# A change to a kernel

A Trainium2 kernel in raw Bass. Each change is traced through the code before it is run; then its result is given, and at the end why.

## The inputs

From the reference program:

~~~python
D_MODEL = 1024
BATCH = 1
SEQ = 512
DEPTH = 2
CHUNK = 64
EPS = 1e-6
ATT_HEAD_DIM = 64
ATT_Q_HEADS = 8
ATT_KV_HEADS = 2
ATT_GROUP = ATT_Q_HEADS // ATT_KV_HEADS
WINDOW = 128
SGU_BLOCK = 128
SGU_GROUPS = 8
SGU_GROUP_DIM = 64
SGU_WIDTH = SGU_GROUPS * SGU_GROUP_DIM
Q_W = ATT_Q_HEADS * ATT_HEAD_DIM
KV_W = ATT_KV_HEADS * ATT_HEAD_DIM
IN_W = Q_W + 2 * KV_W + 2 * SGU_WIDTH
MIX_W = Q_W + SGU_WIDTH
D_FF = 4 * D_MODEL
kernel_name = "hybrid_swa_sink_alibi_gmlp_block"
_drawn_inputs = setup_inputs
def setup_inputs(seed: int = 0) -> dict:
    key = jax.random.key(seed)
    ks = jax.random.split(key, 12)
    f32 = jnp.float32
    x = jax.random.normal(ks[0], (BATCH, SEQ, D_MODEL), f32)
    norm_mix = 1.0 + 0.05 * jax.random.normal(ks[1], (DEPTH, D_MODEL), f32)
    w_in = jax.random.normal(ks[2], (DEPTH, D_MODEL, IN_W), f32) * D_MODEL ** -0.5
    sinks = 0.5 * jax.random.normal(ks[3], (DEPTH, ATT_Q_HEADS), f32)
    w_s = jax.random.normal(ks[4], (DEPTH, SGU_GROUPS, SGU_BLOCK, SGU_BLOCK), f32) * SGU_BLOCK ** -0.5
    b_s = 1.0 + 0.1 * jax.random.normal(ks[5], (DEPTH, SGU_GROUPS, SGU_BLOCK), f32)
    w_o = jax.random.normal(ks[6], (DEPTH, MIX_W, D_MODEL), f32) * MIX_W ** -0.5
    norm_ffn = 1.0 + 0.05 * jax.random.normal(ks[7], (DEPTH, D_MODEL), f32)
    w_up = jax.random.normal(ks[8], (DEPTH, D_MODEL, D_FF), f32) * D_MODEL ** -0.5
    w_down = jax.random.normal(ks[9], (DEPTH, D_FF, D_MODEL), f32) * D_FF ** -0.5
    norm_final = 1.0 + 0.05 * jax.random.normal(ks[10], (D_MODEL,), f32)
    return {"x": x, "norm_mix": norm_mix, "w_in": w_in, "sinks": sinks,
            "w_s": w_s, "b_s": b_s, "w_o": w_o, "norm_ffn": norm_ffn,
            "w_up": w_up, "w_down": w_down, "norm_final": norm_final}
def setup_inputs(seed=0):
    import zlib
    import numpy as np
    out = dict(_drawn_inputs(seed))
    spreads = {}
    factors = {'sinks': 6.901}
    for name, (base, spread) in spreads.items():
        noise = np.random.default_rng([zlib.crc32(name.encode()), seed]).standard_normal(out[name].shape)
        drawn = base * np.exp(spread * noise) if base else spread * noise
        out[name] = __import__('jax').numpy.asarray(drawn.astype(out[name].dtype))
    for name, factor in factors.items():
        out[name] = (out[name] * factor).astype(out[name].dtype)
    return out
~~~

## The kernel

This version passes the check below. Parts that the changes do not touch are left out, as marked.

~~~python
from contextlib import ExitStack
import concourse.bass as bass
from concourse import mybir
F32 = mybir.dt.float32
F32R = mybir.dt.float32r
ALU = mybir.AluOpType
ACT = mybir.ActivationFunctionType
AX = mybir.AxisListType
P = 128
DEPTH = 2
SEQ = 512
D = 1024
KC = D // P
CHUNK = 64
NCH = SEQ // CHUNK
HD = 64
HQ = 8
NT = SEQ // P
GROUPS = 8
FF = 4 * D
QUARTERS = FF // D
EPS = 1e-6
GELU_C = 0.7978845608028654
# ... lines 24 to 35 stand in the diff
UP_BANKS = ((2, 3, 0, 1), (1, 3, 0, 2))
# ... lines 37 to 57 stand in the diff
def up_pos(q, i):
    return MLP_POS + q * PER_QUARTER + i
def down_pos(q, r, g):
    return MLP_POS + q * PER_QUARTER + KC + 2 * r + g
def wo_pos(h, g):
    return WO_POS + h * 4 + g
# ... lines 64 to 86 stand in the diff
    return len(PRODUCTS[r][2])
ADDS_DOWN = 2 * sum(adds_of(r) for r in range(len(PRODUCTS)))
ADDS = 2 * NT + QUARTERS * ADDS_DOWN
# ... lines 90 to 103 left out
def up_bank(q, i):
    return 2 * UP_BANKS[q % 2][i // 2] + i % 2
def down_bank(q, r, k):
    return 2 * UP_BANKS[q % 2][PRODUCTS[r][1]] + k
def build(nc, x, gains, weights, sinks, ws, bs, alibi, ident_in, out):
    with ExitStack() as ctx:
        def sb(name, shape, dt=F32):
# ... lines 111 to 119 stand in the diff
        gbc = sb("gbc", [P, D])
        ss = sb("ss", [P, NORMS * NT])
        rt = sb("rt", [P, NORMS * NT])
# ... lines 123 to 130 left out
        gsum = sb("gsum", [P, NT, GROUPS])
        gvar = sb("gvar", [P, NT, GROUPS])
        grstd = sb("grstd", [P, NT, GROUPS])
# ... lines 134 to 164 stand in the diff
        const_landed = sem("const_landed")
        gate_landed = sem("gate_landed")
# ... lines 167 to 170 left out
        whi_ready = sem("whi_ready")
        low_by_pool = sem("low_by_pool")
        low_by_dve = sem("low_by_dve")
        w_used = sem("w_used")
# ... lines 175 to 217 left out
        relu_ready = sem("relu_ready")
        hid_ready = sem("hid_ready")
        factors_ready = sem("factors_ready")
        weights_summed = sem("weights_summed")
        hid_hi = sem("hid_hi")
        hid_lo = sem("hid_lo")
        out_ready = sem("out_ready")
        out_stored = sem("out_stored")
        def bank(l, i):
            return banks[i ^ 4 if l % 2 else i]
# ... lines 228 to 233 left out
        def turn_bank(l, i, b):
            return bank(l, 2 * (i % 2) + b)
        def raw_at(slot):
            return raw[:, slot, :] if slot < 4 else rawx[:, slot - 4, :]
# ... lines 238 to 247 stand in the diff
            def load(row, slot):
                sp.dma_start(raw_at(slot), weights[row]).then_inc(raw_landed[slot], 16)
            def load_mix(l, pos):
# ... lines 251 to 280 stand in the diff
                if n:
                    sp.wait_ge(xn_ready, n * NT)
                sp.dma_start(gbc[:, :], gains[n:n + 1, :].broadcast_to([P, D])).then_inc(gain_landed, 16)
            def load_gate(l):
                lo, hi = slice(0, CHUNK), slice(CHUNK, P)
                sp.dma_start(wst[lo, :, :], ws[l][lo, :, :]).then_inc(gate_landed, 16)
                sp.dma_start(wst[hi, :, CHUNK:P], ws[l][hi, :, CHUNK:P]).then_inc(gate_landed, 16)
                for r in range(2):
                    src = bs[l, r].rearrange("(a c) i -> a (c i)", a=1).broadcast_to([HD, 4 * P])
# ... lines 290 to 297 left out
            for l in range(DEPTH):
                for pos in range(2 if l == 0 else 0, MLP_POS):
                    load_mix(l, pos)
                    if pos == K_POS:
                        load_gate(l)
# ... lines 303 to 317 stand in the diff
                for h in range(2 if i == NT - 1 else 1):
                    sp.wait_ge(out_ready, i + h + 1)
                    cols = slice(h * 512, (h + 1) * 512) if i == NT - 1 else slice(0, D)
                    sp.dma_start(out[t][:, cols], xt[:, t, cols]).then_inc(out_stored, 16)
            sp.wait_ge(out_stored, 16 * (NT + 1))
        @block.gpsimd
# ... lines 324 to 334 stand in the diff
                s = n % SLOTS
                if weights_move:
                    pe.matmul(o, hi[:, tokens], wlo[:, s, wc], start=first, stop=False)
# ... lines 338 to 389 left out
            def mixed_tiles(l, after_tile):
                for t in range(NT):
                    for g in range(4):
# ... lines 393 to 399 left out
                        if t == NT - 1:
                            mm.then_inc(w_used, 1)
# ... lines 402 to 409 left out
            def product_banks(l, q, r, k):
                if r in READ_BEFORE:
                    pe.wait_ge(x_added, added_down(l, q, READ_BEFORE[r], k))
                else:
                    pe.wait_ge(relu_ready, (l * QUARTERS + q) * KC + 2 * PRODUCTS[r][1] + k + 1)
            def product(l, q, r):
# ... lines 416 to 423 stand in the diff
                        mm = product_step(l, q, r, j, k)
                        if k == 0 and j == PAIRS - 1:
                            mm.then_inc(tile_done, 1)
                    if j % 2:
                        mm.then_inc(w_used, 1)
            def last_products(l, q, after):
                for k in range(2):
                    for r in (M5, M7):
                        product_banks(l, q, r, k)
                        for j in range(PAIRS):
                            if k == 0 and j % 2 == 0:
                                wait_low(pe, nth(l, down_pos(q, r, j // 2)))
# ... lines 436 to 438 left out
                            if k == 1 and j % 2:
                                mm.then_inc(w_used, 1)
# ... lines 441 to 517 left out
            for l in range(DEPTH):
# ... lines 519 to 571 left out
                early, late = slice(0, HALF), slice(HALF, SEQ)
# ... lines 573 to 576 left out
                for m in range(3):
                    up(l, 0, m, late).then_inc(w_used, 1)
                for q in range(QUARTERS):
                    for i in range(3 if q == 0 else 0, KC):
                        up(l, q, i).then_inc(w_used, 1)
                    for r in (M3, M4, M2, M1, M6):
                        product(l, q, r)
                    if q < QUARTERS - 1:
                        product(l, q, M5)
                        product(l, q, M7)
                    else:
                        last_products(l, q, lambda i: turn(2 * l + 2, i - 1) if i and l < DEPTH - 1 else None)
# ... lines 589 to 601 stand in the diff
            def squares(norm, i):
# ... lines 603 to 607 left out
                elif i < 2:
                    act.wait_ge(x_added, added_down(l - 1, QUARTERS - 1, M6, i))
                else:
                    act.wait_ge(x_added, added_down(l - 1, QUARTERS - 1, M7, i - 2))
# ... lines 612 to 616 left out
            def turned_high(norm, i):
                l, t = norm // 2, order(norm)[i]
                for b in range(2):
                    act.wait_ge(turned, norm * 8 + i * 2 + b + 1)
                    act.copy(xhi[:, 4 * b:4 * b + 4, tok(t)],
                             turn_bank(l, i, b)[:, :].rearrange("p (c k) -> p c k", c=4)).then_inc(xhi_ready, 1)
            act.dma_start(ident[:, :], ident_in).then_inc(ident_landed, 16)
# ... lines 624 to 630 stand in the diff
            squares(0, 0)
# ... lines 632 to 638 left out
            turned_high(0, 2)
# ... lines 640 to 645 stand in the diff
                def gelu_bank(k):
                    return bank(l, 4 + k) if k < 4 else bank(l, (k - 4 + 6) % 4)
                def gelu_square(k):
                    if k < 3:
                        act.wait_ge(gv_done, l * 3 + (k + 1))
                    elif k == 3:
                        act.wait_ge(w_used, nth(l, GV_POS + 3) + 1)
                    else:
                        act.wait_ge(w_used, nth(l, U_POS + k - 4) + 1)
                    if k >= 2:
                        act.wait_ge(gelu_ready, l * 8 + (k - 1))
                    act.activation(pp[:, k % 2, :], gelu_bank(k)[:, :], ACT.Square).then_inc(square_ready, 1)
# ... lines 658 to 674 left out
                def take_values():
                    for nh in range(2):
                        act.wait_ge(vband_filled, l * 2 + (nh + 1))
                        act.copy(vband[:, 4 * nh:4 * nh + 4, :],
                                 bank(l, 4 + nh)[:, :].rearrange("p (n k) -> p n k", n=4)).then_inc(vband_taken, 1)
                def take_turned(ci):
                    c = C_ORDER[ci]
                    for f in range(2 * ci, 2 * ci + 2):
                        act.wait_ge(pt_filled, l * 8 + (f + 1))
                        act.copy(band[:, c, 4 * (f % 2):4 * (f % 2) + 4, :],
                                 bank(l, 4 + (f + 2) % 4)[:, :].rearrange("p (n k) -> p n k", n=4)).then_inc(pt_taken, 1)
                def product_high(pr):
                    act.wait_ge(sgu_ready, l * 4 + (pr + 1))
                    act.copy(ahi[:, 4 + pr, :], sq[:, pr % 2, :]).then_inc(sgu_hi, 1)
                def attended_high(b):
                    act.wait_ge(pv_filled, l * 4 + (b + 1))
                    act.copy(ahi[:, 0:4, tok(b)].rearrange("p t (n q) -> p t n q", n=2),
                             bank(l, 4 + b)[:, :].rearrange("p (n t q) -> p t n q", n=2, t=4)).then_inc(att_hi, 1)
                gelu_square(0)
                gelu_square(1)
# ... lines 695 to 734 stand in the diff
                product_high(1)
# ... lines 736 to 741 left out
                attended_high(1)
# ... lines 743 to 751 stand in the diff
                        if t and norm < NORMS - 1:
                            turned_high(norm, t - 1)
                        squares(norm, t)
                        if t == 2 and first is not None:
                            high(first)
                            high(first + 1)
                    if first is not None:
# ... lines 759 to 793 stand in the diff
        def _(dve):
# ... lines 795 to 807 left out
            def turned_low(norm, i):
                l, t = norm // 2, order(norm)[i]
                for b in range(2):
                    dve.wait_ge(xhi_ready, norm * 8 + i * 2 + b + 1)
                    dve.tensor_tensor(xlo[:, 4 * b:4 * b + 4, tok(t)],
                                      turn_bank(l, i, b)[:, :].rearrange("p (c k) -> p c k", c=4),
# ... lines 814 to 820 stand in the diff
            normed(0, 0)
# ... lines 822 to 829 left out
            dve.wait_ge(const_landed, 16 * 3)
            for l in range(DEPTH):
                def take(pos, dst):
                    dve.wait_ge(w_used, nth(l, pos) + 1)
# ... lines 834 to 849 left out
                def centre(i):
# ... lines 851 to 854 left out
                    dve.scalar_tensor_tensor(
                        by_group(gv[:, t, :]), gsum[:, t, :].rearrange("p (g a) -> p g a", a=1).broadcast_to([P, GROUPS, HD]),
                        -1.0 / HD, by_group(gv[:, t, :]), ALU.mult, ALU.add).then_inc(centred, 1)
# ... lines 858 to 861 left out
                def normed_gates():
# ... lines 863 to 865 left out
                    for t in range(NT):
                        dve.tensor_tensor(by_group(gv[:, t, :]), by_group(gv[:, t, :]),
                                          grstd[:, t, :].rearrange("p (g a) -> p g a", a=1).broadcast_to([P, GROUPS, HD]),
                                          ALU.mult).then_inc(vn_ready, 1)
                def scores(ci):
                    c = C_ORDER[ci]
                    for f in range(2 * ci, 2 * ci + 2):
                        dve.wait_ge(scores_filled, l * 4 + (2 * (f // 4) + f % 2 + 1))
# ... lines 874 to 886 stand in the diff
                    dve.wait_ge(rowmax_ready, l * 4 + (ci + 1))
# ... lines 888 to 891 left out
                    dve.tensor_scalar(sinkarg[:, c, :], negmax[:, c, :], s_col, None, ALU.add).then_inc(sinkarg_ready, 1)
                def normalise(ci):
                    c = C_ORDER[ci]
                    dve.wait_ge(exps_done, l * 4 + (ci + 1))
                    dve.tensor_tensor(dsum[:, c, :], den[:, c, :], sinkexp[:, c, :], ALU.add).then_inc(dsum_ready, 1)
# ... lines 897 to 899 left out
                    dve.tensor_tensor(band[:, c, :, :], band[:, c, :, :],
                                      rden[:, c, :].rearrange("p (n a) -> p n a", a=1).broadcast_to([P, NCH, P]),
                                      ALU.mult).then_inc(probs_ready, 1)
# ... lines 903 to 985 left out
                def add(h, t):
                    if t < NT - 1:
                        dve.wait_ge(tile_done, tiled(l, h, t))
                    else:
                        dve.wait_ge(w_used, nth(l, wo_pos(h, 3)) + 1)
# ... lines 991 to 995 left out
                for t in range(NT):
                    add(1, t)
                    if t:
# ... lines 999 to 1046 stand in the diff
                    else:
                        dve.wait_ge(w_used, nth(l, down_pos(q, r, 1)) + 1)
                    for row, col, sign in PRODUCTS[r][2]:
                        before = [(p, i) for p in range(r) for i, at in enumerate(PRODUCTS[p][2]) if at[:2] == (row, col)]
                        if before:
                            p, i = before[-1]
                            dve.wait_ge(x_added, added_down(l, q, p, k) - adds_of(p) + i + 1)
# ... lines 1054 to 1092 stand in the diff
                        add_product(QUARTERS - 1, M6, i)
                    else:
# ... lines 1095 to 1100 left out
                    else:
                        close(norm, i)
                        t, c = order(norm)[i], norm * NT + i
                        for h in range(2 if i == NT - 1 else 1):
                            cols = slice(h * 512, (h + 1) * 512) if i == NT - 1 else slice(0, D)
                            dve.scalar_tensor_tensor(xt[:, t, cols], xt[:, t, cols], rr[:, c:c + 1], gbc[:, cols],
                                                     ALU.mult, ALU.mult).then_inc(out_ready, 1)
                if l < DEPTH - 1:
                    turned_low(norm, NT - 1)
def kernel(**inputs):
# ... lines 1111 to 1133 left out
    mlp = np.concatenate([up, down], axis=2).reshape(L, -1, P, D)
    stream = np.concatenate([gv_part, tiles(k_cols), tiles(q_cols), tiles(v_cols), tiles(u_cols), wo, mlp],
# ... lines 1136 to 1147 stand in the diff
        "weights_in": stream,
# ... lines 1149 to 1155 stand in the diff
    nc = bacc.Bacc("TRN2", target_bir_lowering=False, num_devices=1)
    ap = {k: nc.dram_tensor(k, v.shape, mybir.dt.from_np(v.dtype), kind="ExternalInput").ap()
# ... lines 1158 to 1163 left out
~~~

## The check

Each version is built for the chip and then run in the instruction-level simulator with its race detector on. The run must end, and the outputs must be finite and agree with the reference within bounds. A version can fail by a data race, a semaphore race, a deadlock, NaN or inf, wrong values, a read of memory that it has not written, or a refusal by the build. The simulator fills memory that was never written with NaN and refuses most reads of bytes that still belong to an earlier tile.

## Change 1, to the kernel above

~~~diff
--- before.py
+++ after.py
@@ -24,12 +24,12 @@
 GELU_A = 0.044715
 LOWEST = -3.4028234663852886e38
 HALF = SEQ // 2
-A12, A11, A22, F1, F2, F5, F6, F7, A21 = range(9)
+A12, A11, A22, F1, F7, F2, F5, F6, A21 = range(9)
 FACTORS = 7
 M3, M4, M2, M1, M6, M5, M7 = range(7)
-PRODUCTS = ((A11, 0, ((0, 1, 1), (1, 1, 1))), (A22, 1, ((0, 0, 1), (1, 0, 1))), (F2, 2, ((1, 0, 1), (1, 1, -1))),
-            (F1, 0, ((0, 0, 1), (1, 1, 1))), (F6, 1, ((1, 1, 1),)), (F5, 2, ((0, 1, 1), (0, 0, -1))),
-            (F7, 0, ((0, 0, 1),)))
+PRODUCTS = ((A11, 0, ((0, 0, 1), (1, 0, 1))), (A22, 1, ((0, 1, 1), (1, 1, 1))), (F2, 2, ((1, 1, 1), (1, 0, -1))),
+            (F1, 0, ((0, 1, 1), (1, 0, 1))), (F6, 1, ((1, 0, 1),)), (F5, 2, ((0, 0, 1), (0, 1, -1))),
+            (F7, 0, ((0, 1, 1),)))
 READ_BEFORE = {M1: M3, M6: M4, M5: M2, M7: M1}
 PAIRS = KC // 2
 UP_ORDER = (0, 4, 1, 5, 2, 6, 3, 7)
@@ -37,21 +37,19 @@
 GV_POS, K_POS, Q_POS, V_POS, U_POS, WO_POS, MLP_POS = 0, 4, 5, 9, 10, 14, 22
 PER_QUARTER = KC + 2 * len(PRODUCTS)
 PER_LAYER = MLP_POS + QUARTERS * PER_QUARTER
-SLOTS = 4
+SLOTS = 5
 WARM = 10
-RAW_SLOTS = 10
+RAW_SLOTS = 8
 B11, B12, B21, B22 = range(4)
-BLOCK_SLOT = (0, 4, 2, 8)
-PRODUCT_SLOT = (6, 2, 0, 0, 4, 8, 6)
-PRODUCT_BLOCK = (None, None, B11, None, None, B22, None)
-SUMS = (M3, M4, M6, M1, M7)
-MIX_LOADS = (5, 5, 6, 6, 0, 0, 0, 0, 0, 0)
-QUARTER_LOADS = (2, 2, 2, 2, 2, 2, 1, 1, 1, 1)
+PRODUCT_SLOT = (0, 2, 4, 4, 0, 6, 2)
+PRODUCT_BLOCKS = ((B11, B21), (B22, B12), (B12,), None, (B11, B12), (B21,), (B22, B21))
+MIX_LOADS = (5, 5, 6, 6, 0, 0, 0, 0)
+QUARTER_LOADS = (4, 4, 4, 4, 1, 1, 1, 1)
+QUARTER_ADDS = 2
 QUARTER_ROWS = 2 * KC
 LAYER_ROWS = MLP_POS + QUARTERS * QUARTER_ROWS
 MIX_PAIRS = ((4, 5), (6, 0), (1, 2), (3, 7))
 C_ORDER = (0, 2, 1, 3)
-LOW_BY_DVE = (0,)
 NORMS = 2 * DEPTH + 1
 def nth(l, pos):
     return l * PER_LAYER + pos
@@ -64,23 +62,37 @@
 def loads(l, slot):
     return l * (MIX_LOADS[slot] + QUARTERS * QUARTER_LOADS[slot])
 def mix_slot(pos):
-    return (2, 3, 0, 1)[pos % 4]
-def source(n):
+    return (pos + 2) % 4
+def block_loads(l, q, r, g):
+    slot = PRODUCT_SLOT[r] + g
+    late = 4 if r in (M6, M7) else 3 if r in (M3, M4) else 1
+    return loads(l, slot) + MIX_LOADS[slot] + q * QUARTER_LOADS[slot] + late
+def block_adds(l, q, r):
+    return (l * QUARTERS + q) * QUARTER_ADDS + (2 if r in (M6, M7) else 1)
+def up_loads(l, q, i):
+    return loads(l, i % 4) + MIX_LOADS[i % 4] + q * QUARTER_LOADS[i % 4] + i // 4 + 1
+def raw_slot(n):
     l, pos = divmod(n, PER_LAYER)
     if pos < MLP_POS:
-        slot = mix_slot(pos)
-        return slot, loads(l, slot) + pos // 4 + 1
+        return mix_slot(pos)
+    i = (pos - MLP_POS) % PER_QUARTER
+    return i % 4 if i < KC else PRODUCT_SLOT[(i - KC) // 2] + i % 2
+def low_by_vector(n):
+    l, pos = divmod(n, PER_LAYER)
+    if pos < MLP_POS:
+        return n == 0
     q, i = divmod(pos - MLP_POS, PER_QUARTER)
     if i < KC:
-        return i, loads(l, i) + MIX_LOADS[i] + q * QUARTER_LOADS[i] + 1
+        return q > 0 or i > 4
     r, g = divmod(i - KC, 2)
-    slot = PRODUCT_SLOT[r] + g
-    return slot, None if PRODUCT_BLOCK[r] is None else block_loads(l, q, PRODUCT_BLOCK[r], g)
-def block_loads(l, q, b, g):
-    slot = BLOCK_SLOT[b] + g
-    return loads(l, slot) + MIX_LOADS[slot] + (q + 1) * QUARTER_LOADS[slot]
-def summed_weights(l, q, r, g):
-    return ((l * QUARTERS + q) * len(SUMS) + SUMS.index(r)) * 2 + g + 1
+    return g == 0 or r in (M3, M4, M1)
+LOWS_BY_DVE = [0]
+for _n in range(DEPTH * PER_LAYER):
+    LOWS_BY_DVE.append(LOWS_BY_DVE[-1] + low_by_vector(_n))
+def block_row(l, q, b, g):
+    return l * LAYER_ROWS + MLP_POS + q * QUARTER_ROWS + KC + 2 * b + g
+def summed_weights(l, q, g):
+    return (l * QUARTERS + q) * 2 + g + 1
 def order(norm):
     return (2, 3, 0, 1) if norm and norm % 2 == 0 else (0, 1, 2, 3)
 def adds_of(r):
@@ -111,9 +123,29 @@
             return ctx.enter_context(nc.sbuf_tensor(name, shape, dt))
         def sem(name):
             return ctx.enter_context(nc.semaphore(name))
-        raw = sb("raw", [P, 4, D])
         whi = sb("whi", [P, SLOTS, D], F32R)
         wlo = sb("wlo", [P, SLOTS, D], F32R)
+        with ExitStack() as mixer:
+            def sbm(name, shape, dt=F32):
+                return mixer.enter_context(nc.sbuf_tensor(name, shape, dt))
+            ahi = sbm("ahi", [P, KC, SEQ], F32R)
+            alo = sbm("alo", [P, KC, SEQ], F32R)
+            qt = sbm("qt", [P, NCH, 4, CHUNK])
+            vband = sbm("vband", [P, NCH, P])
+            band = sbm("band", [P, 4, NCH, P])
+            ut = sbm("ut", [P, 4, SEQ])
+            gv = sbm("gv", [P, NT, SEQ])
+            pp = sbm("pp", [P, 2, SEQ])
+            sq = sbm("sq", [P, 2, SEQ])
+            kt = sbm("kt", [P, CHUNK + SEQ])
+            vt = sbm("vt", [P, CHUNK + SEQ])
+        fhi = sb("fhi", [P, FACTORS, PAIRS, HALF], F32R)
+        flo = sb("flo", [P, FACTORS, PAIRS, HALF], F32R)
+        hid = sb("hid", [P, A21 + 1, HALF])
+        z = sb("z", [P, 2, SEQ])
+        rawx = sb("rawx", [P, RAW_SLOTS - 4, D])
+        sb("rest", [P, 896])
+        raw = sb("raw", [P, 4, D])
         xt = sb("xt", [P, NT, D])
         xhi = sb("xhi", [P, KC, SEQ], F32R)
         xlo = sb("xlo", [P, KC, SEQ], F32R)
@@ -134,31 +166,13 @@
         wst = sb("wst", [P, GROUPS, P])
         bsb = sb("bsb", [P, 4, P])
         sink = sb("sink", [P, DEPTH * 4])
-        bias = sb("bias", [P, 4, 2, P])
+        bias = sb("bias", [P, 4, P])
         ident = sb("ident", [P, P])
         eps = sb("eps", [P, 2])
         root = sb("root", [P, 1])
-        with ExitStack() as mixer:
-            def sbm(name, shape, dt=F32):
-                return mixer.enter_context(nc.sbuf_tensor(name, shape, dt))
-            ahi = sbm("ahi", [P, KC, SEQ], F32R)
-            alo = sbm("alo", [P, KC, SEQ], F32R)
-            qt = sbm("qt", [P, NCH, 4, CHUNK])
-            vband = sbm("vband", [P, NCH, P])
-            band = sbm("band", [P, 4, NCH, P])
-            ut = sbm("ut", [P, 4, SEQ])
-            gv = sbm("gv", [P, NT, SEQ])
-            pp = sbm("pp", [P, 2, SEQ])
-            sq = sbm("sq", [P, 2, SEQ])
-            kt = sbm("kt", [P, CHUNK + SEQ])
-            vt = sbm("vt", [P, CHUNK + SEQ])
-        fhi = sb("fhi", [P, FACTORS, PAIRS, HALF], F32R)
-        flo = sb("flo", [P, FACTORS, PAIRS, HALF], F32R)
-        hid = sb("hid", [P, A21 + 1, HALF])
-        z = sb("z", [P, 2, SEQ])
-        rawx = sb("rawx", [P, RAW_SLOTS - 4, D])
         banks = [ctx.enter_context(nc.psum_tensor(f"bank{i}", [P, 512], F32)) for i in range(8)]
         raw_landed = [sem(f"raw_landed{s}") for s in range(RAW_SLOTS)]
+        sum_landed = [sem(f"sum_landed{s}") for s in range(4)]
         x_landed = [sem(f"x_landed{t}") for t in range(NT)]
         gain_landed = sem("gain_landed")
         ident_landed = sem("ident_landed")
@@ -238,10 +252,10 @@
         def tok(t):
             return slice(t * P, (t + 1) * P)
         def wait_low(engine, n):
-            if n in LOW_BY_DVE:
-                engine.wait_ge(low_by_dve, sum(i <= n for i in LOW_BY_DVE))
+            if low_by_vector(n):
+                engine.wait_ge(low_by_dve, LOWS_BY_DVE[n + 1])
             else:
-                engine.wait_ge(low_by_pool, n + 1 - sum(i <= n for i in LOW_BY_DVE))
+                engine.wait_ge(low_by_pool, n + 1 - LOWS_BY_DVE[n + 1])
         block = ctx.enter_context(nc.Block())
         @block.sync
         def _(sp):
@@ -251,30 +265,26 @@
                 if pos >= 4:
                     wait_low(sp, nth(l, pos - 4))
                 elif l:
-                    sp.wait_ge(weights_summed, summed_weights(l - 1, QUARTERS - 1, M7, pos % 2))
-                    if pos >= 2:
-                        wait_low(sp, nth(l - 1, down_pos(QUARTERS - 1, M1, pos % 2)))
+                    wait_low(sp, nth(l - 1, down_pos(QUARTERS - 1, M7 if pos < 2 else M6, pos % 2)))
                 load(l * LAYER_ROWS + pos, mix_slot(pos))
             def load_up(l, q, i):
-                if q == 0 and i < 4:
+                if i >= 4:
+                    wait_low(sp, nth(l, up_pos(q, i - 4)))
+                elif q == 0:
                     wait_low(sp, nth(l, MLP_POS - 4 + i))
-                elif q == 0:
-                    sp.wait_ge(w_used, nth(l, wo_pos(1, 3)) + 1)
-                elif i < 4:
-                    sp.wait_ge(weights_summed, summed_weights(l, q - 1, M7, i % 2))
-                    if i < 2:
-                        wait_low(sp, nth(l, down_pos(q - 1, M1, i)))
                 else:
-                    wait_low(sp, nth(l, down_pos(q - 1, M6 if i < 6 else M7, i % 2)))
-                load(l * LAYER_ROWS + MLP_POS + q * QUARTER_ROWS + i, i)
-            def load_block(l, q, b, g):
-                if b != B22:
-                    wait_low(sp, nth(l, up_pos(q, BLOCK_SLOT[b] + g)))
+                    wait_low(sp, nth(l, down_pos(q - 1, M6 if i < 2 else M7, i % 2)))
+                load(l * LAYER_ROWS + MLP_POS + q * QUARTER_ROWS + i, i % 4)
+            def load_block(l, q, r, g):
+                if r in (M3, M4):
+                    wait_low(sp, nth(l, up_pos(q, 4 + PRODUCT_SLOT[r] + g)))
+                elif r in (M6, M7):
+                    wait_low(sp, nth(l, down_pos(q, M3 if r == M6 else M4, g)))
                 elif q == 0:
                     sp.wait_ge(w_used, nth(l, wo_pos(1, 3)) + 1)
                 else:
-                    wait_low(sp, nth(l, down_pos(q - 1, M5, g)))
-                load(l * LAYER_ROWS + MLP_POS + q * QUARTER_ROWS + KC + 2 * b + g, BLOCK_SLOT[b] + g)
+                    wait_low(sp, nth(l, down_pos(q - 1, M1 if r == M2 else M5, g)))
+                load(block_row(l, q, PRODUCT_BLOCKS[r][0], g), PRODUCT_SLOT[r] + g)
             def load_x(t):
                 sp.dma_start(xt[:, t, :], x[t]).then_inc(x_landed[t], 16)
             def load_gain(n):
@@ -303,15 +313,16 @@
                     if pos == U_POS:
                         load_gain(2 * l + 1)
                 for q in range(QUARTERS):
-                    for i in range(6):
+                    for i in range(4):
                         load_up(l, q, i)
-                    for g in range(2):
-                        load_block(l, q, B22, g)
-                    for i in range(6, KC):
+                    for r in (M2, M5):
+                        for g in range(2):
+                            load_block(l, q, r, g)
+                    for i in range(4, KC):
                         load_up(l, q, i)
-                    for b in (B11, B21, B12):
+                    for r in (M3, M4, M6, M7):
                         for g in range(2):
-                            load_block(l, q, b, g)
+                            load_block(l, q, r, g)
                     if q == 0:
                         load_gain(2 * l + 2)
             for i, t in enumerate(order(NORMS - 1)):
@@ -324,11 +335,29 @@
         def _(pool):
             pool.memset(eps[:, 0:1], EPS)
             pool.memset(eps[:, 1:2], 4 * EPS).then_inc(eps_set, 1)
-            for n in range(DEPTH * PER_LAYER):
-                if n not in LOW_BY_DVE:
-                    pool.wait_ge(whi_ready, n + 1)
-                    pool.tensor_tensor(wlo[:, n % SLOTS, :], raw_at(source(n)[0]), whi[:, n % SLOTS, :], ALU.subtract) \
-                        .then_inc(low_by_pool, 1)
+            def low(n):
+                pool.wait_ge(whi_ready, n + 1)
+                pool.tensor_tensor(wlo[:, n % SLOTS, :], raw_at(raw_slot(n)), whi[:, n % SLOTS, :], ALU.subtract) \
+                    .then_inc(low_by_pool, 1)
+            def add_block(l, q, r, g):
+                slot = PRODUCT_SLOT[r] + g
+                pool.wait_ge(raw_landed[slot], 16 * block_loads(l, q, r, g))
+                pool.dma_start(raw_at(slot), weights[block_row(l, q, PRODUCT_BLOCKS[r][1], g)], accum_op=ALU.add) \
+                    .then_inc(sum_landed[slot], 16)
+            for l in range(DEPTH):
+                for pos in range(1 if l == 0 else 0, MLP_POS):
+                    low(nth(l, pos))
+                for q in range(QUARTERS):
+                    for i in range(5 if q == 0 else 0):
+                        low(nth(l, up_pos(q, i)))
+                    for r in (M3, M4, M6):
+                        for g in range(2):
+                            add_block(l, q, r, g)
+                    low(nth(l, down_pos(q, M2, 1)))
+                    for g in range(2):
+                        add_block(l, q, M7, g)
+                    for r in (M6, M5, M7):
+                        low(nth(l, down_pos(q, r, 1)))
         @block.tensor
         def _(pe):
             def three(o, hi, lo, n, wc, tokens, first, last, weights_move):
@@ -416,8 +445,8 @@
                 for j in range(PAIRS):
                     if j % 2 == 0:
                         wait_low(pe, nth(l, down_pos(q, r, j // 2)))
-                    if r in (M3, M2):
-                        pe.wait_ge(hid_lo, ((l * QUARTERS + q) * PAIRS + j) * 2 + (2 if r == M2 else 1))
+                    if r in (M3, M4):
+                        pe.wait_ge(hid_lo, ((l * QUARTERS + q) * PAIRS + j) * 2 + (2 if r == M4 else 1))
                     for k in range(2):
                         if j == 0:
                             product_banks(l, q, r, k)
@@ -589,13 +618,21 @@
         @block.scalar
         def _(act):
             def high(n):
-                slot, landed = source(n)
-                if landed is not None:
-                    act.wait_ge(raw_landed[slot], 16 * landed)
+                l, pos = divmod(n, PER_LAYER)
+                slot = raw_slot(n)
+                if pos < MLP_POS:
+                    act.wait_ge(raw_landed[slot], 16 * (loads(l, slot) + pos // 4 + 1))
                 else:
-                    l, pos = divmod(n, PER_LAYER)
                     q, i = divmod(pos - MLP_POS, PER_QUARTER)
-                    act.wait_ge(weights_summed, summed_weights(l, q, (i - KC) // 2, i % 2))
+                    r, g = divmod(i - KC, 2)
+                    if i < KC:
+                        act.wait_ge(raw_landed[slot], 16 * up_loads(l, q, i))
+                    elif r in (M2, M5):
+                        act.wait_ge(raw_landed[slot], 16 * block_loads(l, q, r, g))
+                    elif r == M1:
+                        act.wait_ge(weights_summed, summed_weights(l, q, g))
+                    else:
+                        act.wait_ge(sum_landed[slot], 16 * block_adds(l, q, r))
                 if n >= SLOTS:
                     act.wait_ge(w_used, n - SLOTS + 1)
                 act.activation(whi[:, n % SLOTS, :], raw_at(slot), ACT.Copy).then_inc(whi_ready, 1)
@@ -624,7 +661,7 @@
             act.dma_start(gbc[:, :], gains[0:1, :].broadcast_to([P, D])).then_inc(gain_landed, 16)
             act.wait_ge(eps_set, 1)
             act.activation(root[:, :], eps[:, 0:1], ACT.Sqrt)
-            act.dma_start(bias[:, :, :, :].rearrange("p c a k -> p (c a k)"), alibi).then_inc(const_landed, 16)
+            act.dma_start(bias[:, :, :].rearrange("p c k -> p (c k)"), alibi).then_inc(const_landed, 16)
             for r in range(2):
                 src = sinks[:, r].rearrange("(a l) c -> a (l c)", a=1).broadcast_to([HD, DEPTH * 4])
                 act.dma_start(sink[r * HD:(r + 1) * HD, :], src).then_inc(const_landed, 16)
@@ -640,6 +677,7 @@
             high(2)
             turned_high(0, 3)
             high(3)
+            high(4)
             for l in range(DEPTH):
                 def hi(pos):
                     high(nth(l, pos))
@@ -695,40 +733,40 @@
                 tanh(0)
                 gelu_square(2)
                 tanh(1)
-                hi(4)
+                hi(5)
                 centred_square(0)
-                hi(5)
+                hi(6)
                 tanh(2)
                 centred_square(1)
-                hi(6)
+                hi(7)
                 gelu_square(3)
-                hi(7)
+                hi(8)
                 tanh(3)
                 centred_square(2)
                 centred_square(3)
                 act.wait_ge(gvar_ready, l * 4 + 4)
                 act.activation(grstd[:, :, :], gvar[:, :, :], ACT.Sqrt, scale=1.0 / HD, bias=eps[:, 1:2]) \
                     .then_inc(gstd_ready, 1)
-                hi(8)
                 hi(9)
                 hi(10)
                 hi(11)
+                hi(12)
                 softmax(0)
-                hi(12)
+                hi(13)
                 softmax(1)
-                hi(13)
+                hi(14)
                 softmax(2)
-                hi(14)
+                hi(15)
                 take_values()
                 gelu_square(4)
                 tanh(4)
                 softmax(3)
-                hi(15)
+                hi(16)
                 gelu_square(5)
                 tanh(5)
                 take_turned(0)
                 take_turned(1)
-                hi(16)
+                hi(17)
                 gelu_square(6)
                 tanh(6)
                 product_high(0)
@@ -743,9 +781,9 @@
                 attended_high(2)
                 attended_high(3)
                 product_high(3)
-                hi(17)
+                hi(18)
                 act.activation(root[:, :], eps[:, 0:1], ACT.Sqrt)
-                for g in range(4):
+                for g in range(1, 4):
                     hi(wo_pos(1, g))
                 def close_half(norm, first):
                     for t in range(NT):
@@ -759,35 +797,35 @@
                         high(first + 2)
                         high(first + 3)
                         turned_high(norm, NT - 1)
+                        high(first + 4)
                 close_half(2 * l + 1, nth(l, up_pos(0, 0)))
-                def hidden_square(q, i):
+                def hidden(q, i):
                     c = (l * QUARTERS + q) * KC + i
+                    act.wait_ge(w_used, nth(l, up_pos(q, i)) + 1)
+                    act.activation(z[:, i % 2, :], bank(l, up_bank(q, i))[:, :], ACT.Relu).then_inc(relu_ready, 1)
                     act.wait_ge(relu_ready, c + 1)
                     if i % 2 == 0 and c:
                         act.wait_ge(hid_lo, c)
                     to = hid[:, A12:A22 + 1:A22 - A12, :] if i % 2 else hid[:, A11:A21 + 1:A21 - A11, :]
                     act.activation(to, z[:, i % 2, :].rearrange("p (b t) -> p b t", b=2), ACT.Square) \
                         .then_inc(hid_ready, 1)
-                def hidden_high(q, j):
-                    act.wait_ge(hid_ready, (l * QUARTERS + q) * KC + 2 * j + 2)
-                    act.copy(fhi[:, 0:F1 - A11, j, :], hid[:, A11:F1, :]).then_inc(hid_hi, 1)
+                def a11_high(q, j):
+                    act.wait_ge(hid_ready, (l * QUARTERS + q) * KC + 2 * j + 1)
+                    act.copy(fhi[:, 0, j, :], hid[:, A11, :]).then_inc(hid_hi, 1)
                 def factors_high(q, j):
                     act.wait_ge(factors_ready, (l * QUARTERS + q) * PAIRS + j + 1)
-                    act.copy(fhi[:, F1 - A11:, j, :], hid[:, F1:A21, :]).then_inc(hid_hi, 1)
+                    act.copy(fhi[:, 1:, j, :], hid[:, A22:A21, :]).then_inc(hid_hi, 1)
                 for q in range(QUARTERS):
-                    for i in range(KC - 1):
-                        hi(up_pos(q, i) + 4)
-                        hidden_square(q, i)
-                        if i % 2:
-                            hidden_high(q, i // 2)
-                            factors_high(q, i // 2)
-                    hidden_square(q, KC - 1)
-                    hidden_high(q, PAIRS - 1)
-                    hi(up_pos(q, KC - 1) + 4)
-                    factors_high(q, PAIRS - 1)
-                    for r in range(len(PRODUCTS) if q < QUARTERS - 1 else M5):
-                        for g in range(2):
-                            hi(down_pos(q, r, g) + 4)
+                    for j in range(PAIRS):
+                        hidden(q, 2 * j)
+                        a11_high(q, j)
+                        hi(up_pos(q, 2 * j) + SLOTS)
+                        hidden(q, 2 * j + 1)
+                        hi(up_pos(q, 2 * j + 1) + SLOTS)
+                        factors_high(q, j)
+                    last = q == QUARTERS - 1
+                    for n in range(down_pos(q, M3, 0), down_pos(q, M6, 0) if last else down_pos(q, M7, 1) + 1):
+                        hi(n + SLOTS)
                 act.activation(root[:, :], eps[:, 0:1], ACT.Sqrt)
                 close_half(2 * l + 2, nth(l + 1, 0) if l < DEPTH - 1 else None)
         @block.vector
@@ -814,7 +852,7 @@
                                       xhi[:, 4 * b:4 * b + 4, tok(t)], ALU.subtract).then_inc(xlo_ready, 1)
             def low(n):
                 dve.wait_ge(whi_ready, n + 1)
-                dve.tensor_tensor(wlo[:, n % SLOTS, :], raw_at(source(n)[0]), whi[:, n % SLOTS, :], ALU.subtract) \
+                dve.tensor_tensor(wlo[:, n % SLOTS, :], raw_at(raw_slot(n)), whi[:, n % SLOTS, :], ALU.subtract) \
                     .then_inc(low_by_dve, 1)
             dve.memset(pp[:, :, :], 1.0).then_inc(warm_set, 1)
             dve.memset(wst[P // 2:P, :, 0:P // 2], 0.0).then_inc(zeros_set, 1)
@@ -874,13 +912,14 @@
                         src = bank(l, 4 + f % 4)
                         first = 1 if f % 2 == 0 else 0
                         if first:
-                            dve.scalar_tensor_tensor(band[:, c, 0, :], src[:, 0:P], HD ** -0.5, bias[:, c, 1, :],
-                                                     ALU.mult, ALU.add)
+                            dve.memset(band[:, c, 0, 0:CHUNK], LOWEST)
+                            dve.scalar_tensor_tensor(band[:, c, 0, CHUNK:], src[:, CHUNK:P], HD ** -0.5,
+                                                     bias[:, c, CHUNK:], ALU.mult, ALU.add)
                         n0 = 4 * (f % 2)
                         dve.scalar_tensor_tensor(
                             band[:, c, n0 + first:n0 + 4, :],
                             src[:, first * P:].rearrange("p (n k) -> p n k", k=P), HD ** -0.5,
-                            bias[:, c, 0:1, :].broadcast_to([P, 4 - first, P]), ALU.mult, ALU.add) \
+                            bias[:, c:c + 1, :].broadcast_to([P, 4 - first, P]), ALU.mult, ALU.add) \
                             .then_inc(scores_taken, 1)
                     dve.wait_ge(scores_taken, l * 8 + (2 * ci + 2))
                     dve.tensor_reduce(rowmax[:, c, :], band[:, c, :, :], AX.X, ALU.max).then_inc(rowmax_ready, 1)
@@ -999,48 +1038,32 @@
                         turned_low(2 * l + 1, t - 1)
                     normed(2 * l + 1, t)
                 turned_low(2 * l + 1, NT - 1)
-                def rectified(q, i):
-                    c = (l * QUARTERS + q) * KC + i
-                    dve.wait_ge(w_used, nth(l, up_pos(q, i)) + 1)
-                    if i >= 2:
-                        dve.wait_ge(hid_ready, c - 1)
-                    dve.tensor_scalar(z[:, i % 2, :], bank(l, up_bank(q, i))[:, :], 0.0, None, ALU.max) \
-                        .then_inc(relu_ready, 1)
-                def factors(q, j):
+                def a11_low(q, j):
                     c = (l * QUARTERS + q) * PAIRS + j
                     dve.wait_ge(hid_hi, 2 * c + 1)
-                    dve.tensor_tensor(flo[:, 0:F1 - A11, j, :], hid[:, A11:F1, :], fhi[:, 0:F1 - A11, j, :],
-                                      ALU.subtract).then_inc(hid_lo, 1)
-                    dve.tensor_tensor(hid[:, F2, :], hid[:, A21, :], hid[:, A22, :], ALU.add)
-                    dve.tensor_tensor(hid[:, F1, :], hid[:, A11, :], hid[:, A22, :], ALU.add)
-                    dve.tensor_tensor(hid[:, F6, :], hid[:, A21, :], hid[:, A11, :], ALU.subtract)
-                    dve.tensor_tensor(hid[:, F5, :], hid[:, A11, :], hid[:, A12, :], ALU.add)
-                    dve.tensor_tensor(hid[:, F7, :], hid[:, A12, :], hid[:, A22, :], ALU.subtract)                         .then_inc(factors_ready, 1)
+                    dve.tensor_tensor(flo[:, 0, j, :], hid[:, A11, :], fhi[:, 0, j, :], ALU.subtract).then_inc(hid_lo, 1)
+                def factors(q, j):
+                    dve.wait_ge(hid_ready, (l * QUARTERS + q) * KC + 2 * j + 2)
+                    dve.tensor_tensor(hid[:, F1, :], hid[:, A11, :], hid[:, A22, :], ALU.subtract)
+                    outer = hid[:, A12:A21 + 1:A21 - A12, :]
+                    dve.tensor_tensor(hid[:, F7:F2 + 1, :], outer, hid[:, A22:A22 + 1, :].broadcast_to([P, 2, HALF]),
+                                      ALU.subtract)
+                    dve.tensor_tensor(hid[:, F5:F6 + 1, :], outer, hid[:, A11:A11 + 1, :].broadcast_to([P, 2, HALF]),
+                                      ALU.subtract).then_inc(factors_ready, 1)
+                def factors_low(q, j):
+                    c = (l * QUARTERS + q) * PAIRS + j
                     dve.wait_ge(hid_hi, 2 * c + 2)
-                    dve.tensor_tensor(flo[:, F1 - A11:, j, :], hid[:, F1:A21, :], fhi[:, F1 - A11:, j, :],
-                                      ALU.subtract).then_inc(hid_lo, 1)
-                def block_landed(q, b, g):
-                    dve.wait_ge(raw_landed[BLOCK_SLOT[b] + g], 16 * block_loads(l, q, b, g))
-                def sum_weights(r, g, a, b, op):
-                    dve.tensor_tensor(raw_at(PRODUCT_SLOT[r] + g), raw_at(a + g), raw_at(b + g), op)                         .then_inc(weights_summed, 1)
-                def sum_w3(q, g):
-                    block_landed(q, B22, g)
-                    block_landed(q, B12, g)
-                    wait_low(dve, nth(l, up_pos(q, PRODUCT_SLOT[M3] + g)))
-                    sum_weights(M3, g, BLOCK_SLOT[B12], BLOCK_SLOT[B22], ALU.subtract)
-                def sum_w4(q, g):
-                    block_landed(q, B11, g)
-                    block_landed(q, B21, g)
-                    sum_weights(M4, g, BLOCK_SLOT[B21], BLOCK_SLOT[B11], ALU.subtract)
-                def sum_w6(g):
-                    sum_weights(M6, g, BLOCK_SLOT[B11], BLOCK_SLOT[B12], ALU.add)
-                def sum_w1(q, g):
+                    dve.tensor_tensor(flo[:, 1:, j, :], hid[:, A22:A21, :], fhi[:, 1:, j, :], ALU.subtract) \
+                        .then_inc(hid_lo, 1)
+                def low_up(q, i):
+                    low(nth(l, up_pos(q, i)))
+                def low_down(q, r, g):
+                    low(nth(l, down_pos(q, r, g)))
+                def sum_m1(q, g):
                     wait_low(dve, nth(l, down_pos(q, M2, g)))
-                    sum_weights(M1, g, BLOCK_SLOT[B11], BLOCK_SLOT[B22], ALU.add)
-                def sum_w7(q, g):
-                    wait_low(dve, nth(l, down_pos(q, M3, g)))
-                    dve.wait_ge(weights_summed, summed_weights(l, q, M1, g))
-                    sum_weights(M7, g, PRODUCT_SLOT[M4], PRODUCT_SLOT[M1], ALU.add)
+                    dve.wait_ge(raw_landed[PRODUCT_SLOT[M5] + g], 16 * block_loads(l, q, M5, g))
+                    b12, b21 = raw_at(PRODUCT_SLOT[M1] + g), raw_at(PRODUCT_SLOT[M5] + g)
+                    dve.tensor_tensor(b12, b12, b21, ALU.subtract).then_inc(weights_summed, 1)
                 def add_product(q, r, k):
                     if k == 0:
                         dve.wait_ge(tile_done, tiled_down(l, q, r))
@@ -1054,39 +1077,50 @@
                         block = xt[:, 2 * row + k, col * 512:(col + 1) * 512]
                         dve.tensor_tensor(block, block, bank(l, down_bank(q, r, k))[:, :],
                                           ALU.add if sign > 0 else ALU.subtract).then_inc(x_added, 1)
+                def add_both(q, r):
+                    add_product(q, r, 0)
+                    add_product(q, r, 1)
                 for q in range(QUARTERS):
-                    for j in range(2):
-                        rectified(q, 2 * j)
-                        rectified(q, 2 * j + 1)
-                        factors(q, j)
-                    sum_w3(q, 0)
-                    sum_w3(q, 1)
-                    sum_w4(q, 0)
-                    sum_w4(q, 1)
-                    rectified(q, 4)
-                    rectified(q, 5)
+                    a11_low(q, 0)
+                    low_up(q, 5)
+                    factors(q, 0)
+                    low_up(q, 6)
+                    factors_low(q, 0)
+                    a11_low(q, 1)
+                    low_up(q, 7)
+                    factors(q, 1)
+                    low_down(q, M3, 0)
+                    factors_low(q, 1)
+                    a11_low(q, 2)
+                    low_down(q, M3, 1)
                     factors(q, 2)
-                    sum_w6(0)
-                    rectified(q, 6)
-                    sum_w6(1)
-                    rectified(q, 7)
+                    low_down(q, M4, 0)
+                    factors_low(q, 2)
+                    a11_low(q, 3)
+                    low_down(q, M4, 1)
                     factors(q, 3)
-                    add_product(q, M3, 0)
-                    add_product(q, M3, 1)
-                    sum_w1(q, 0)
-                    sum_w1(q, 1)
-                    add_product(q, M4, 0)
-                    add_product(q, M4, 1)
-                    add_product(q, M2, 0)
-                    add_product(q, M2, 1)
-                    sum_w7(q, 0)
-                    sum_w7(q, 1)
-                    add_product(q, M1, 0)
-                    add_product(q, M1, 1)
+                    low_down(q, M2, 0)
+                    factors_low(q, 3)
+                    sum_m1(q, 0)
+                    sum_m1(q, 1)
+                    add_both(q, M3)
+                    low_down(q, M1, 0)
+                    low_down(q, M1, 1)
+                    add_both(q, M4)
+                    low_down(q, M6, 0)
+                    add_both(q, M2)
+                    low_down(q, M5, 0)
+                    add_both(q, M1)
+                    low_down(q, M7, 0)
                     if q < QUARTERS - 1:
-                        for r in (M6, M5, M7):
-                            add_product(q, r, 0)
-                            add_product(q, r, 1)
+                        add_both(q, M6)
+                        low_up(q + 1, 0)
+                        low_up(q + 1, 1)
+                        add_both(q, M5)
+                        low_up(q + 1, 2)
+                        low_up(q + 1, 3)
+                        add_both(q, M7)
+                        low_up(q + 1, 4)
                 norm = 2 * l + 2
                 for i in range(NT):
                     if i < 2:
@@ -1136,12 +1170,11 @@
                             axis=1).reshape(L * LAYER_ROWS, P, D)
     norms = np.stack([a["norm_mix"][0], a["norm_ffn"][0], a["norm_mix"][1], a["norm_ffn"][1], a["norm_final"]])
     dist = np.abs(np.arange(CHUNK)[:, None] + CHUNK - np.arange(P)[None, :])
-    alibi = np.zeros((2, CHUNK, 4, 2, P), np.float32)
+    alibi = np.zeros((2, CHUNK, 4, P), np.float32)
     for c in range(4):
         for r in range(2):
             head = 4 * (c // 2) + 2 * (c % 2) + r
-            alibi[r, :, c, 0] = alibi[r, :, c, 1] = -(2.0 ** (-8.0 * (head + 1) / HQ)) * dist
-    alibi[:, :, :, 1, :CHUNK] = LOWEST
+            alibi[r, :, c] = -(2.0 ** (-8.0 * (head + 1) / HQ)) * dist
     arrays = {
         "x_in": a["x"][0].reshape(NT, P, D),
         "gains_in": norms,
@@ -1149,7 +1182,7 @@
         "sinks_in": a["sinks"].reshape(L, 4, 2).transpose(2, 0, 1),
         "ws_in": a["w_s"].transpose(0, 3, 1, 2),
         "bs_in": a["b_s"].reshape(L, 4, 2, P).transpose(2, 0, 1, 3),
-        "alibi_in": alibi.reshape(P, 8 * P),
+        "alibi_in": alibi.reshape(P, 4 * P),
         "ident_in": np.eye(P, dtype=np.float32),
     }
     arrays = {k: np.ascontiguousarray(v) for k, v in arrays.items()}
~~~

### Trace

1. The diff, hunk by hunk.
- Constants: factor indices and `PRODUCTS` change; `SLOTS` 4→5, `RAW_SLOTS` 10→8, new slot and block tables.
- Helpers: `raw_slot`, `low_by_vector`, `LOWS_BY_DVE`, `block_loads`, `block_adds`, `up_loads`.
- Buffers: the mixer scope moves ahead of `raw`; `rest` is added; `bias` halves; `sum_landed` is added.
- `wait_low`, `load_mix`, `load_up`, `load_block` and the sync loop follow the new tables.
- Pool: lows plus accumulating DMAs (`add_block`).
- PE: the `hid_lo` wait covers M3 and M4.
- ACT: new waits in `high`, bias view, `high(4)`, mixer `hi` shifted by one, `close_half` gains `high(first + 4)`, and the quarter loop is rewritten with Relu on ACT.
- DVE: score masking, factors, lows, `sum_m1`, add order.
- Host: alibi becomes [128, 512].

2. Does the new algebra still form the product? M3 = A11(B11+B21), M4 = A22(B22+B12), M2 = (A21−A22)B12, M1 = (A11−A22)(B12−B21), M6 = (A21−A11)(B11+B12), M5 = (A12−A11)B21, M7 = (A12−A22)(B22+B21). C00 = M3+M5, C01 = M4+M1−M5+M7, C10 = M3−M2+M1+M6 and C11 = M4+M2 each expand to the right sum. The `PRODUCTS` signs match. Indices are A12=0, A11=1, A22=2, F1=3, F7=4, F2=5, F5=6, F6=7, A21=8; `0:9:8` gives A12 and A21, and `hid[:, A22:A21]` is six factors for `fhi[:, 1:]`.

3. Does the overlay fit? Mixer bytes: 16384·2 + 8192 + 4096 + 16384 + 8192·2 + 4096·2 + 2304·2 = 90624. Overlay: 28672·2 + 9216 + 4096 + 16384 = 87040, plus `rest` 3584 = 90624, so `raw` starts past both. The printed tensors sum thus: whi and wlo 40960, mixer 90624, raw 16384, xt/xhi/xlo 49152, gbc 4096, wst 4096, bsb 2048, bias 2048, ident 512, small ones about 600. That is about 210520 of the roughly 212992 usable bytes the Trainium skill gives under SBUF. Lines 123 to 130 are left out; the change itself adds 8192 − 2048 − 4608 = 1536 bytes. No refusal is shown.

4. Is `rawx` written while mixer data lives there? `load_block` for M2 and M5 at q=0 waits `w_used, nth(l, wo_pos(1, 3)) + 1`, the last output-projection use. Going the other way, the layer 1 `take` writes wait on PE work that follows every low.

5. Scores: `memset(band[:, c, 0, 0:CHUNK], LOWEST)` and the 64:128 write are disjoint, and together cover chunk 0. `bias[:, c:c + 1, :]` broadcasts to 3 or 4 chunks. The `scores_filled` wait stands before both.

6. Raw slot counts. Slot 0 per quarter: up 0, up 4, M3, M6, matching late values 1, 2, 3, 4 and `QUARTER_LOADS` 4. Slot 4 gets one load, M2. M1 overwrites that slot in place after `wait_low(dve, nth(l, down_pos(q, M2, g)))`. `add_block` waits for the full 16-multiple before accumulating, as the Trainium skill's DMA rules require beside another write of the same bytes. `high` waits `sum_landed` at 16·1 or 16·2 in the first quarter; M3 precedes M6 in that slot.

7. Does the within-quarter order block anywhere? Index a quarter 0..21: up 0–7, M3 8–9, M4 10–11, M2 12–13, M1 14–15, M6 16–17, M5 18–19, M7 20–21. At j=1 ACT reaches high 8, after hidden 3. It needs the M3 add, hence low of up 4, which Pool does early when q=0. DVE `low_down(q, M3, 0)` follows `factors(q, 1)`; its high is issued after hidden 3. At j=3 high 12 is issued before `factors_high(q, 3)`, and DVE does low 12 before `factors_low(q, 3)`: compatible. Pool adds M6 before low 13; the M6 load needs lows 8 and 9 from DVE, which come earlier. The middle closes.

8. Is every `high(n)` issued exactly once? `whi_ready` is a running count and lows wait for `n + 1`. Layer start: highs 0–4 (`high(4)` initially, `high(first + 4)` later). Mixer: `hi(5)`…`hi(18)`, then `for g in range(1, 4)` gives 19–21. `close_half(2 * l + 1, …)` gives up 0–4. The up loop gives `up + SLOTS`: 5–12.

For q=0, 1, 2 the tail runs n = 8..21, issuing 13..26, that is 13–21 and the next quarter's 0–4. Exact.

For q=3 the stop is `down_pos(q, M6, 0)` = 16, exclusive: n = 8..15 issues 13..20. Index 21, M7 with g=1, needs n=16, which is not in the range. In the old code, `range(... M5)` with `+ 4` reached 17+4 = 21. With five slots the stop cuts one step early.

9. Could anything else issue it? After the loop come `act.activation(root…)` and `close_half(2 * l + 2, nth(l + 1, 0) …)`. The latter's printed body issues `high(first)` onwards, `first` being layer 1 position 0, n = 110. The missing one is n = 109 (22 + 3·22 + 21). No line issues it.

10. Could a later increment stand in for it? At q=3 `whi_ready` stops at 109. Pool's `low(nth(l, down_pos(q, M7, 1)))` waits for 110. PE in `last_products`, k=0, r=M7, j=2, executes `wait_low(pe, nth(l, down_pos(q, r, j // 2)))` for n=109; `low_by_vector` is false there (g=1, r=M7), so it waits on `low_by_pool`.

ACT's next `whi_ready` increment is `high(first)` inside `if t == 2`, after `squares(norm, 2)`. That call waits `x_added` at `added_down(l - 1, QUARTERS - 1, M7, i - 2)`, M7 with k=0. Under `add_product`, DVE adds that only after `tile_done`, which PE increments at j = 3 of M7, behind its j=2 wait. So ACT waits for DVE, DVE for PE, PE for Pool, and Pool for ACT. `turned_high` in the t=1 and t=2 trips increments only `xhi_ready`.

11. Remaining places. `hidden` at even i waits `hid_lo, c`, so A11 and A21 are not overwritten before their lows; the odd blocks follow on the same wait. Next-quarter loads into slots 0–3 wait for lows of M6 and M7. Slot 7, read by `sum_m1`, is covered through `weights_summed` before M5's high. Lines 822 to 829, which should hold the first DVE low, are left out. No earlier fault was found.

12. Weighing: the cycle at the end of layer 0's last quarter rests on fixed counts and holds on every schedule. Nothing before it appeared certain or likely to fail. The forecast is that the run stalls there, with Pool waiting for `whi_ready` 110.

Verdict before the run: it deadlocks (chance of passing: 4 in 100).

### Result

The version deadlocked.

~~~text
DeadlockException: Deadlock detected!
simulate(): machine quiescent with 65 timeline(s) still parked — deadlock:
  core 0 I-267: parked on SemWait { wait: SyncWait { sync_type: semaphore, id: 125, ant_name: Some("low_by_pool"), wait_mode: sem_ge_imm, wait_value: Some(42), wait_reg: None }, receive_overhead_ns: 0 }
  core 0 I-3299: parked on SemWait { wait: SyncWait { sync_type: semaphore, id: 125, ant_name: Some("low_by_pool"), wait_mode: sem_ge_imm, wait_value: Some(42), wait_reg: None }, receive_overhead_ns: 29 }
~~~

## Trying a fix

Steps 8 to 10 found this fault. Count 42 of `low_by_pool` is layer 0's last M7 with g=1, n=109. Waits for it are printed in `last_products` and in `load_mix(1, 1)`, likely I-3299 and I-267. A repair must issue that `high` before `close_half`.

~~~diff
--- before.py
+++ after.py
@@ -825,5 +825,5 @@
                         factors_high(q, j)
                     last = q == QUARTERS - 1
-                    for n in range(down_pos(q, M3, 0), down_pos(q, M6, 0) if last else down_pos(q, M7, 1) + 1):
+                    for n in range(down_pos(q, M3, 0), down_pos(q, M6, 1) if last else down_pos(q, M7, 1) + 1):
                         hi(n + SLOTS)
                 act.activation(root[:, :], eps[:, 0:1], ACT.Sqrt)
~~~

The last quarter now issues `high` for 13 to 21, so `whi_ready` reaches 110 and Pool makes its 42nd low. The added call waits for `w_used` 105, given by M6 with g=0 before `last_products`, and for M7's accumulated sum, so it closes no new cycle. No space changes. Layer 1 has not been reached: its writes over `rawx` and the left-out lines are the main risk, but the printed orderings appear sound. Chance of passing: 83 in 100.

The patched version passed the check.

The run confirms that one more `hi` in the shortened loop lets both layers finish with agreeing outputs, though not on a chip. The patch cures the fault and gives up no part of the change. The cause's "must issue that `high` before `close_half`" is too strict: by the printed lines it has to precede `squares(norm, 2)`, which `close_half` itself calls. Whether the `turned_high` calls ahead of that need it sooner rests on left-out lines of `last_products`. "Layer 1 has not been reached" is too broad: if I-267 is the wait of `load_mix(1, 1)`, the sync engine had already issued `load_mix(1, 0)`. No other printed loop shows the slip.

## Why change 1 failed

A producer that runs `SLOTS` tiles ahead must end its last trip exactly `SLOTS` tiles before the end, unless the tiles left over are issued elsewhere, early enough. The old loop did: its last trip, M6 with g=1, stood four tiles before the quarter's last, matching four slots. The change moved the stop by two tiles where the fifth slot called for one.

A chip would hang too: the Trainium skill lists unsatisfiable semaphore waits as a cause of hangs, and no schedule supplies the increment.

The trace in hindsight. The forecast was right. Step 8 decided it, by counting each `high` against five slots; steps 9 and 10 closed the cycle. Step 10's claim that M7's `tile_done` comes at j = 3 rests on left-out lines of `last_products`; only `product` prints that increment. Its `squares` and M7-add links also pass partly through left-out lines. Because the run started, the open space total of step 3 is settled: the build accepted it. The pass of the patched version bears out step 11, which found no other fault in the places it checked. One detail of step 11 is wrong: A21 has no low of its own, and what the wait on `hid_lo` guards there is the subtractions in `factors` that read A21.

To carry over. When a change alters the depth of a slot ring whose producer runs a fixed number of tiles ahead, recount the first and last indices issued by every loop, above all the shortened last trip, and check that each tile is produced exactly once.
